# A change to a kernel

A Trainium2 kernel in Tile for eight cores. Each change is traced through the code before it is run; then its result is given, and at the end why.

## The inputs

From the reference program:

~~~python
D_MODEL = 1024
BATCH = 1
SEQ = 1024
DEPTH = 1
MIX_WIDTH = D_MODEL
DIFF_WIDTH = MIX_WIDTH // 2
RET_WIDTH = MIX_WIDTH - DIFF_WIDTH
N_DIFF_HEADS = 4
DIFF_V_DIM = DIFF_WIDTH // N_DIFF_HEADS
DIFF_QK_DIM = DIFF_V_DIM // 2
N_RET_HEADS = 4
RET_V_DIM = RET_WIDTH // N_RET_HEADS
RET_QK_DIM = RET_V_DIM // 2
DIFF_QK_COLS = N_DIFF_HEADS * 2 * DIFF_QK_DIM
RET_QK_COLS = N_RET_HEADS * RET_QK_DIM
SPLIT_SIZES = (DIFF_QK_COLS, DIFF_QK_COLS, DIFF_WIDTH, RET_QK_COLS, RET_QK_COLS, RET_WIDTH, RET_WIDTH)
SPLIT_POINTS = (512, 1024, 1536, 1792, 2048, 2560)
IN_COLS = 3072
ROPE_THETA = 500000.0
ROPE_FRACTION = 4
RET_THETA = 10000.0
Q_BLOCK = 128
RET_CHUNK = 128
N_KEYS = 128
N_EXPERTS = N_KEYS * N_KEYS
PEER_HEADS = 8
PEER_TOPK = 16
PEER_KEY_DIM = 256
PEER_TOKEN_BLOCK = 128
EPS = 1e-6
kernel_name = 'hybrid_diffattn_retnet_peer_encoder'
_drawn_inputs = setup_float32
def setup_float32(seed: int = 0) -> dict:
    key = jax.random.key(0)
    ks = jax.random.split(key, 16)
    f32 = jnp.float32
    nrm = jax.random.normal
    x = nrm(ks[0], (BATCH, SEQ, D_MODEL), f32)
    attn_norm_g = 1.0 + 0.02 * nrm(ks[1], (DEPTH, D_MODEL), f32)
    w_in = nrm(ks[2], (DEPTH, D_MODEL, IN_COLS), f32) * D_MODEL ** -0.5
    diff_lambda = 0.1 * nrm(ks[3], (DEPTH, 4, DIFF_QK_DIM), f32)
    diff_norm_g = 1.0 + 0.02 * nrm(ks[4], (DEPTH, DIFF_V_DIM), f32)
    gammas = 1.0 - jnp.exp2(-5.0 - jnp.arange(N_RET_HEADS, dtype=f32))
    base = jnp.log(-jnp.log(gammas))
    ret_log_decay = base[None, None, :] + 0.05 * nrm(ks[5], (DEPTH, 2, N_RET_HEADS), f32)
    ret_norm_g = 1.0 + 0.02 * nrm(ks[6], (DEPTH, N_RET_HEADS, RET_V_DIM), f32)
    w_out = nrm(ks[7], (DEPTH, MIX_WIDTH, D_MODEL), f32) * MIX_WIDTH ** -0.5
    ffn_norm_g = 1.0 + 0.02 * nrm(ks[8], (DEPTH, D_MODEL), f32)
    peer_w_query = nrm(ks[9], (DEPTH, D_MODEL, PEER_HEADS * PEER_KEY_DIM), f32) * D_MODEL ** -0.5
    peer_sub_keys = nrm(ks[10], (DEPTH, PEER_HEADS, 2, N_KEYS, PEER_KEY_DIM // 2), f32) * (PEER_KEY_DIM // 2) ** -0.5
    peer_u = nrm(ks[11], (DEPTH, N_EXPERTS, D_MODEL), f32) * D_MODEL ** -0.5
    peer_v = nrm(ks[12], (DEPTH, N_EXPERTS, D_MODEL), f32) * PEER_HEADS ** -0.5
    final_norm_g = 1.0 + 0.02 * nrm(ks[13], (D_MODEL,), f32)
    return {'x': x, 'attn_norm_g': attn_norm_g, 'w_in': w_in, 'diff_lambda': diff_lambda,
            'diff_norm_g': diff_norm_g, 'ret_log_decay': ret_log_decay, 'ret_norm_g': ret_norm_g,
            'w_out': w_out, 'ffn_norm_g': ffn_norm_g, 'peer_w_query': peer_w_query,
            'peer_sub_keys': peer_sub_keys, 'peer_u': peer_u, 'peer_v': peer_v,
            'final_norm_g': final_norm_g}
def setup_float32(seed=0):
    import zlib
    import numpy as np
    out = dict(_drawn_inputs(seed))
    spreads = {}
    factors = {'diff_lambda': 5.582,
     'diff_norm_g': 10.19,
     'ret_norm_g': 11.058,
     'ffn_norm_g': 7.558,
     'final_norm_g': 20.765}
    for name, (base, spread) in spreads.items():
        noise = np.random.default_rng([zlib.crc32(name.encode()), seed]).standard_normal(out[name].shape)
        drawn = base * np.exp(spread * noise) if base else spread * noise
        out[name] = __import__('jax').numpy.asarray(drawn.astype(out[name].dtype))
    for name, factor in factors.items():
        out[name] = (out[name] * factor).astype(out[name].dtype)
    return out
def setup_inputs():
    return {k: jnp.asarray(v).astype(jnp.bfloat16) for k, v in setup_float32(0).items()}
~~~

## The kernel

This version passes the check below. Parts that the changes do not touch are left out, as marked.

~~~python
import math
import ml_dtypes
import numpy as np
import concourse.bass as bass
from concourse import mybir
BF = mybir.dt.bfloat16
F32 = mybir.dt.float32
I32 = mybir.dt.int32
ALU = mybir.AluOpType
ACT = mybir.ActivationFunctionType
AX = mybir.AxisListType
RG = [list(range(8))]
PSUM = bass.MemoryType.PSUM
DRAM = bass.MemoryType.DRAM
EPS = 1e-6
PAIRS = [(a, b) for a in range(16) for b in range(16 // (a + 1))]
NPAIR = len(PAIRS)
ND = 6
TD = 16 * ND
NS = 128 - TD
NP = NS // 2
NXB = 5
def input_shard_spec():
    e = (None, ("core_a", "core_b", "hbm"), None)
    return {"x": e}
# ... lines 26 to 53 left out
def kernel(tc, ins, outs):
    nc = tc.nc
    out = outs[0]
    V, S, P, T, Y = nc.vector, nc.scalar, nc.gpsimd, nc.tensor, nc.sync
# ... lines 58 to 68 left out
    MAN = {mybir.EngineType.PE, mybir.EngineType.DVE, mybir.EngineType.Activation}
    def after(inst, prev):
        tc.add_manual_dep(
            inst.ins, prev.ins.name, mybir.DependencyInfo(mybir.DependencyClass.Sync, mybir.DependencyReason.DATA), reason="gate"
        )
    def send(name, dst, src, kind, pat, **kw):
        with tc.collective(replica_groups=RG, shared_outs=[dst], sems=1, stream=name) as cc:
            n = cc.remote_dma_broadcast_einops(dst, src, remote_sem=cc.sems[0], **{kind: pat}, **kw)
            cc.wait_inc(cc.sems[0], n, acquire=[dst])
    with (
        tc.tile_pool(name="keep", bufs=1) as keep,
        tc.tile_pool(name="dram", bufs=1, space=DRAM) as dram,
        tc.tile_pool(name="sm", bufs=2, space=PSUM) as psm,
    ):
        cs = keep.tile([128, 256], BF, name="cs")
        ident, perm = cs[:, 0:128], cs[:, 128:256]
        core = keep.tile([128, 8], F32, name="core")
        lnb = keep.tile([128, 1], F32, name="lnb")
        irow = keep.tile([128, 128 + NPAIR], I32, name="irow")
        row = keep.tile([128, 512], BF, name="row")
        bones = keep.tile([128, 128], F32, name="bones")
        gfs = keep.tile([128, 128], BF, name="gfs")
        utpool = tc.tile_pool(name="utpool", bufs=1, side="right")
        UT = utpool.__enter__().tile([128, 8, 2048], BF, name="UT")
        wq = [keep.tile([128, 8, 256], BF, name=f"wq{h}") for h in range(8)]
        skT = keep.tile([128, 16, 128], BF, name="skT")
        xown = keep.tile([128, 1024], BF, name="xown")
        xm = keep.tile([128, 1024], F32, name="xm")
        xnT = keep.tile([128, 8, 128], BF, name="xnT")
        st = keep.tile([128, 16], F32, name="st")
        V.memset(lnb[:], math.log(0.125))
        S.activation(st[:, 0:1], lnb[:], ACT.Exp)
        nh = keep.tile([128, 1], F32, name="nh")
        V.memset(nh[:], -0.5)
        def powr(y, v):
            P.tensor_tensor(y, v, nh[:], ALU.pow)
        def newton(y, v, n):
            t = keep.tile([128, n], F32, name=f"nt{n}")
            V.tensor_scalar(t[:].bitcast(I32), v.bitcast(I32), 1, None, ALU.logical_shift_right)
            V.tensor_scalar(y.bitcast(I32), t[:].bitcast(I32), -1.0, float(0x5F3759DF), ALU.mult, ALU.add)
            for _ in range(2):
                V.tensor_tensor(t[:], y, y, ALU.mult)
                V.scalar_tensor_tensor(t[:], t[:], -0.5, v, ALU.mult, ALU.mult)
                V.scalar_tensor_tensor(y, t[:], 1.5, y, ALU.add, ALU.mult)
        with (
            tc.tile_pool(name="big", bufs=3, space=PSUM) as pbig,
            tc.tile_pool(name="ph1", bufs=1) as p1,
            tc.tile_pool(name="ph1b", bufs=2) as p1b,
            tc.tile_pool(name="ustage", bufs=6) as ust,
        ):
            Y.dma_start(out=xown[:], in_=x[:, :])
            wqk = p1.tile([128, 8, 2, 128], BF, name="wqk")
            wv = p1.tile([128, 8, 320], BF, name="wv")
            def wload(dst, col, n):
                return Y.dma_start(out=dst, in_=w_in[:, bass.ds(col, n)].rearrange("(t p) c -> p t c", p=128))
            gat = p1.tile([128, 16], BF, name="gat")
# ... lines 125 to 130 left out
            cst = p1.tile([128, 2048], BF, name="cst")
# ... lines 132 to 134 left out
            ld = p1.tile([128, 8], BF, name="ld")
            lamp = p1.tile([128, 256], BF, name="lamp")
            Y.dma_start(out=ld[:], in_=ins["ret_log_decay"].rearrange("a d h -> a (d h)").partition_broadcast(128))
            Y.dma_start(out=lamp[:], in_=ins["diff_lambda"].rearrange("a d h -> a (d h)").partition_broadcast(128))
            with tc.manual_schedule(engines=MAN):
                gatf = p1.tile([128, 8], F32, name="gatf")
                V.tensor_copy(gatf[:], gat[:, 0:8])
                jk0 = p1b.tile([128, 512], BF, name="raw")
                jk1 = p1b.tile([128, 512], BF, name="u1")
# ... lines 144 to 147 left out
                h = p1.tile([128, 1024], BF, name="h")
                V.tensor_scalar(h[:], xown[:], st[:, 3:4], None, ALU.mult)
                ps = psm.tile([128, 8, 128], BF, name="sm")
                for k in range(8):
                    T.transpose(ps[:, k, :], h[:, k * 128 : (k + 1) * 128], ident)
                xT = p1.tile([128, 8, 128], BF, name="xT")
# ... lines 154 to 156 left out
                pw = pbig.tile([128, 1024], F32, name="big")
                for i in range(24):
                    T.matmul(pw[:, 0:512], lhsT=ident, rhs=cst[:, 0:512], start=True, stop=True)
                hT = keep.tile([128, 8, 8, 128], BF, name="hT", tag="xe")
                send("h", hT[:].rearrange("p r k t -> p r (k t)"), xT[:].rearrange("p k t -> p (k t)"), "repeat", "R p f -> S p R f")
                W = 1408
                ldf = p1.tile([128, 8], F32, name="ldf")
                S.activation(ldf[:], ld[:], ACT.Exp)
                tmp8 = p1.tile([128, 2, 4], F32, name="tmp8")
                V.tensor_tensor(tmp8[:], ldf[:].rearrange("p (d h) -> p d h", d=2), core[:, None, 0:4].to_broadcast([128, 2, 4]), ALU.mult)
                lgs = p1.tile([128, 2], F32, name="lgs")
                V.reduce_sum(lgs[:], tmp8[:], axis=AX.X)
                V.tensor_scalar(lgs[:, 0:1], lgs[:, 0:1], -1.0, None, ALU.mult)
                delta_t = p1b.tile([128, 2048], F32, name="pt")
                e1_t = p1b.tile([128, 2048], F32, name="pt")
# ... lines 172 to 176 left out
                D = p1.tile([128, W], BF, name="D")
                wgate = S.activation(D[:], e1, ACT.Exp, bias=lnb[:])
                lprod = p1.tile([128, 2, 64], F32, name="lprod")
                lv = lamp[:].rearrange("p (i j d) -> p i j d", i=2, j=2)
                V.tensor_tensor(lprod[:], lv[:, :, 0], lv[:, :, 1], ALU.mult)
                lam2 = p1.tile([128, 2], F32, name="lam2")
                V.reduce_sum(lam2[:], lprod[:], axis=AX.X)
                S.activation(lam2[:], lam2[:], ACT.Exp)
                nlam = p1.tile([128, 1], F32, name="nlam")
# ... lines 186 to 190 left out
            qd = p1.tile([65, 1024], BF, name="qd")
            kd = p1.tile([65, 1024], BF, name="kd")
            qr = p1.tile([128, 1024], BF, name="qr")
            kr = p1.tile([128, 1024], BF, name="kr")
            P.memset(kd[64:65, :], 1.0)
            VV = p1.tile([128, 8, 324], BF, name="VV")
            snd = p1.tile([128, 8, 320], BF, name="snd")
            P.memset(VV[:, :, 320:321], 1.0)
            nmx = p1.tile([128, 8], BF, name="nmx")
            th = p1.tile([128, 8, 64], BF, name="th")
            krh = p1.tile([128, 512], BF, name="krh")
            Vrh = p1.tile([128, 4, 128], BF, name="Vrh")
            rp = p1.tile([128, 4, 1024], BF, name="rp")
# ... lines 204 to 206 left out
            def proj(w, hf):
                if hf == 0:
                    bigw[w] = pbig.tile([128, 1024], F32, name="big")
# ... lines 210 to 212 left out
                raw = p1b.tile([128, 512], BF, name="raw")
                S.copy(raw[:], ps)
                sl = slice(hf * 512, hf * 512 + 512)
                u1 = p1b.tile([128, 512], BF, name="u1")
                u2 = p1b.tile([128, 512], BF, name="u2")
# ... lines 218 to 220 left out
            def rope(w, hf):
                u1, u2 = ub[w, hf]
                ps2 = psm.tile([128, 512], F32, name="sm")
                T.matmul(ps2[:], lhsT=ident, rhs=u1[:], start=True, stop=False)
                T.matmul(ps2[:], lhsT=perm, rhs=u2[:], start=False, stop=True)
                sl = slice(hf * 512, hf * 512 + 512)
                dd, rr = ((qd, qr), (kd, kr))[w]
                S.copy(dd[0:64, sl], ps2[0:64, :])
                S.copy(rr[64:128, sl], ps2[64:128, :])
            def vproj(t):
                ps = psm.tile([128, 320], F32, name="sm")
                for k in range(8):
                    T.matmul(ps[:], lhsT=hT[:, t, k, :], rhs=wv[:, k, :], start=k == 0, stop=k == 7)
                S.copy(VV[:, t, 0:320], ps[:])
            def rowmax(t):
                ps = pbig.tile([128, 1024], F32, name="big")
                for n in range(2):
                    T.matmul(ps[:, n * 512 : n * 512 + 512], lhsT=qd[0:64, t * 128 : (t + 1) * 128], rhs=kd[0:64, n * 512 : n * 512 + 512], start=True, stop=True)
                V.tensor_reduce(nmx[:, t : t + 1], ps[:], AX.X, ALU.max, negate=True)
            def maxrow(hf):
                psr = psm.tile([1, 512], F32, name="sm")
                for t in range(4):
                    T.matmul(psr[:, t * 128 : (t + 1) * 128], lhsT=nmx[:, hf * 4 + t : hf * 4 + t + 1], rhs=ident, start=True, stop=True)
                S.copy(qd[64:65, hf * 512 : hf * 512 + 512], psr[:])
            pts = []
            def probs(hf, kk):
                ps = pbig.tile([128, 1024], F32, name="big")
                for n in range(2):
                    kt = kk * 2 + n
                    T.matmul(ps[:, n * 512 : n * 512 + 512], lhsT=kd[:, kt * 128 : (kt + 1) * 128], rhs=qd[:, hf * 512 : hf * 512 + 512], start=True, stop=True)
                S.activation(pts[hf][:, 2 * kk : 2 * kk + 2].rearrange("p a b -> p (a b)"), ps[:], ACT.Exp, scale=0.125)
            def pv(hf, tp):
                ps = psm.tile([128, 2, 132], F32, name="sm")
                for i in range(2):
                    for kt in range(8):
                        T.matmul(ps[:, i, 0:129], lhsT=pts[hf][:, kt, (tp * 2 + i) * 128 : (tp * 2 + i + 1) * 128], rhs=VV[:, kt, 192:321], start=kt == 0, stop=kt == 7)
                rs = p1b.tile([128, 2], F32, name="rs")
                V.reciprocal(rs[:], ps[:, :, 128])
                q0 = hf * 4 + tp * 2
                V.tensor_tensor(snd[:, q0 : q0 + 2, 0:128], ps[:, :, 0:128], rs[:, :, None].to_broadcast([128, 2, 128]), ALU.mult)
            def rscore(kt):
                ps = pbig.tile([128, 1024], F32, name="big")
                for n in range(2):
                    T.matmul(ps[:, n * 512 : n * 512 + 512], lhsT=krh[64:128, kt * 128 : (kt + 1) * 128], rhs=qr[64:128, n * 512 : n * 512 + 512], start=True, stop=True)
                o = 384 - kt * 128
                V.tensor_tensor(rp[:, kt], ps[:], D[:, o : o + 1024], ALU.mult)
            def rpv(tq):
                ps = psm.tile([128, 4, 128], F32, name="sm")
                for i in range(4):
                    t = tq * 4 + i
                    for kt in range(4):
                        T.matmul(ps[:, i], lhsT=rp[:, kt, t * 128 : (t + 1) * 128], rhs=Vrh[:, kt], start=kt == 0, stop=kt == 3)
                S.copy(snd[:, tq * 4 : tq * 4 + 4, 128:256], ps[:])
            with tc.manual_schedule(engines=MAN):
# ... lines 275 to 284 left out
                for hf in range(2):
                    ptt = p1b.tile([128, 8, 512], BF, name="pt")
# ... lines 287 to 329 left out
            def gdma(out, in_):
                after(Y.dma_start(out=out, in_=in_), gate)
            for j in range(6):
                ut = ust.tile([128, 1024], BF, name="ut")
                gdma(ut[:], u_in[j * 128 : (j + 1) * 128, :])
                utiles.append(ut)
            wo = p1.tile([128, 8, 1024], BF, name="wo")
# ... lines 337 to 340 left out
            gffb = p1.tile([128, 1024], BF, name="gffb")
# ... lines 342 to 345 left out
            gsl = p1.tile([8, 256], BF, name="gsl")
# ... lines 347 to 350 left out
            sk = p1.tile([128, 16, 128], BF, name="sk", tag="wqk")
            gdma(sk[:], ins["peer_sub_keys"][0].rearrange("h p n d -> n (h p) d"))
            for j in range(6, 8):
                ut = ust.tile([128, 1024], BF, name="ut")
# ... lines 355 to 358 left out
            def utrans(js, eng):
                ps = pbig.tile([128, 2, 8, 128], BF, name="big")
                for i, j in enumerate(js):
                    for k in range(8):
                        T.transpose(ps[:, i, k], utiles[j][:, k * 128 : (k + 1) * 128], ident)
                    (S.copy if eng is S else V.tensor_copy)(UT[:, :, j * 128 : (j + 1) * 128], ps[:, i])
            rcv = p1.tile([128, 8, 320], BF, name="rcv")
            send("a", rcv[:], snd[:], "rearrange", "R p S f -> S p R f")
            gmf = p1.tile([128, 8], F32, name="gmf")
            rv4 = rcv[:].rearrange("p (h m) f -> p h m f", m=2)
            mixt = p1.tile([128, 2048], BF, name="mixt", tag="cst")
            mix = mixt[:, 0:1024].rearrange("p (k t) -> p k t", k=8)
            mixT = mixt[:, 1024:2048].rearrange("p (k t) -> p k t", k=8)
            av = p1.tile([128, 4, 128], F32, name="av")
            ro = p1.tile([128, 4, 128], F32, name="ro")
            rstat = p1.tile([128, 4, 2], F32, name="rstat")
            vv = p1.tile([128, 8], F32, name="vv")
            rr = p1.tile([128, 8], F32, name="rr")
            ssa = p1.tile([128, 4], F32, name="ssa")
            xn = p1.tile([128, 1024], BF, name="xn", tag="h")
            nh4 = nh[:].to_broadcast([128, 4])
            with tc.manual_schedule(engines=MAN):
                V.tensor_scalar(gmf[:, 0:4], gat[:, 8:9].to_broadcast([128, 4]), 1.0 - lam_init, None, ALU.mult)
                V.tensor_scalar(gmf[:, 4:8], gat[:, 12:16], 0.5, None, ALU.mult)
                psx = [pbig.tile([128, 512], F32, name=f"px{n}", tag="big") for n in range(2)]
                def warm(n):
                    for _ in range(n):
                        T.matmul(psx[0][:], lhsT=ident, rhs=wo[:, 0, 0:512], start=True, stop=True)
# ... lines 387 to 392 left out
                for i in range(2):
                    ptt = p1b.tile([128, 4, 1024], BF, name="pt")
# ... lines 395 to 397 left out
                bss = [p1b.tile([128, 6], F32, name=f"bs{hh}", bufs=1) for hh in range(4)]
# ... lines 399 to 402 left out
                for hh in range(4):
                    jk = p1b.tile([128, 512], BF, name="raw")
# ... lines 405 to 412 left out
                ps = psm.tile([128, 4, 128], BF, name="sm")
# ... lines 414 to 424 left out
                def skt(g):
                    ps = psm.tile([128, 8, 128], BF, name="sm")
                    for k in range(8):
                        T.transpose(ps[:, k], sk[:, g * 8 + k], ident)
                    S.copy(skT[:, g * 8 : g * 8 + 8], ps[:])
                def wout(n, k):
                    T.matmul(psx[n][:], lhsT=mixT[:, k], rhs=wo[:, k, n * 512 : n * 512 + 512], start=k == 0, stop=k == 7)
                ps = psm.tile([128, 4, 128], BF, name="sm")
# ... lines 433 to 439 left out
                for n in range(2):
# ... lines 441 to 443 left out
                    if n == 0:
                        jk = p1b.tile([128, 512], BF, name="raw")
                        S.activation(jk[:], xm[:, 0:512], ACT.Square, accum_out=st[:, 4:5])
                jk = p1b.tile([128, 512], BF, name="u1")
# ... lines 448 to 454 left out
                for n in range(2):
                    ps = psm.tile([128, 4, 128], BF, name="sm")
# ... lines 457 to 459 left out
            xef = keep.tile([128, 8, 8, 128], BF, name="xe", tag="xe")
            xe = xef[:].rearrange("p r k t -> p (r k t)")[:, 0 : 64 * TD].rearrange("p (r k t) -> p r k t", r=8, k=8)
            send("x", xe, xnT[:, :, NS:128], "repeat", "R p k t -> S p R k t")
            xnd = dram.tile([NS, 1024], BF, name="xnd")
            Y.dma_start(out=xnd[:], in_=xn[0:NS, :])
            with tc.manual_schedule(engines=MAN):
# ... lines 466 to 468 left out
                ps = psm.tile([128, 128], F32, name="sm")
                T.matmul(ps[:], lhsT=gsl[:, 0:128], rhs=gsl[:, 128:256], start=True, stop=True)
                S.copy(gfs[:], ps[:])
        with (
            tc.tile_pool(name="big2", bufs=2, space=PSUM, reuse_waits="tile") as pbig,
            tc.tile_pool(name="acc", bufs=1, space=PSUM, reuse_waits="tile") as pacc,
            tc.tile_pool(name="ph2", bufs=1, reuse_waits="tile") as p2,
            tc.manual_schedule(engines=MAN | {mybir.EngineType.Pool}),
        ):
            H = p2.tile([128, 16, 8, TD], BF, name="H")
            vsb = p2.tile([128, 16, 1024], BF, name="vsb")
            selT = p2.tile([128, 3, 128], BF, name="selT")
            eid = p2.tile([128, NS], I32, name="eid")
            dots = p2.tile([128, NS], F32, name="dots")
            wd = p2.tile([128, NS, NS], BF, name="wd")
            P.memset(wd[:], 0.0)
            vx = p2.tile([128, 2, 1024], BF, name="vx")
            gfb = p2.tile([NS, 1024], BF, name="gfb")
            Y.dma_start(out=gfb[:], in_=ins["final_norm_g"][None, :].partition_broadcast(NS))
            ugate = []
            def uphase(j, hooks=()):
                hooks = list(hooks)
                ps = pbig.tile([128, 2, 512], F32, name="big")
                for n in range(2):
                    for k in range(8):
                        if k == 4 and hooks:
                            hooks.pop(0)()
                        ugate.append(T.matmul(ps[:, n, 0 : 4 * TD], lhsT=UT[:, k, j * 128 : (j + 1) * 128], rhs=xe[:, n * 4 : n * 4 + 4, k, :], start=k == 0, stop=k == 7))
                    if hooks:
                        hooks.pop(0)()
                S.activation(H[:, j].rearrange("p (n r) t -> p n (r t)", n=2), ps[:, :, 0 : 4 * TD], ACT.Gelu)
            with (
                tc.tile_pool(name="pt1", bufs=1, reuse_waits="tile") as pt1,
                tc.tile_pool(name="pt2", bufs=2, reuse_waits="tile") as pt2,
            ):
                sE = pt1.tile([128, 16, 128], F32, name="sE")
                v16 = pt1.tile([128, 8, 2, 16], F32, name="v16")
                qss = {}
                def query(g):
                    ps = psm.tile([128, 4, 128], F32, name="sm")
                    for i in range(4):
                        hp = g * 4 + i
                        for k in range(8):
                            T.matmul(ps[:, i], lhsT=wq[hp // 2][:, k, hp % 2 * 128 : hp % 2 * 128 + 128], rhs=xnT[:, k], start=k == 0, stop=k == 7)
                    qss[g] = pt2.tile([128, 4, 128], BF, name="qs")
                    S.copy(qss[g][:], ps[:])
                def score(g):
                    ps = pbig.tile([128, 4, 128], F32, name="sc", tag="big")
                    for i in range(4):
                        T.matmul(ps[:, i], lhsT=qss[g][:, i], rhs=skT[:, g * 4 + i], start=True, stop=True)
                    V.scalar_tensor_tensor(
                        sE[:, g * 4 : g * 4 + 4].bitcast(I32), ps[:].bitcast(I32), -128, lane[:, None, :].to_broadcast([128, 4, 128]), ALU.bitwise_and, ALU.bitwise_or
                    )
                def top16(t):
                    sx = [pt2.tile([128, 128], F32, name=f"sx{p}") for p in range(2)]
                    for p in range(2):
                        V.max(v16[:, t, p, 0:8], sE[:, t * 2 + p])
                    for p in range(2):
                        V.match_replace(sx[p][:], v16[:, t, p, 0:8], sE[:, t * 2 + p], -3e38)
                    for p in range(2):
                        V.max(v16[:, t, p, 8:16], sx[p][:])
# ... lines 530 to 545 left out
                idx = pt1.tile([128, 8, 2, 16], I32, name="idx")
                V.tensor_scalar(idx[:], v16[:].bitcast(I32), 127, None, ALU.bitwise_and)
                ixd = [pt1.tile([128, 8, 16, 2], BF, name=f"ix{p}") for p in range(2)]
                cand = pt1.tile([128, 8, NPAIR], F32, name="cand")
# ... lines 550 to 561 left out
                g16 = pt1.tile([128, 8, 16], F32, name="g16")
                for t in range(0, 8, 2):
                    cx = [pt2.tile([128, NPAIR], F32, name=f"cx{i}") for i in range(2)]
# ... lines 565 to 570 left out
                sel = pt1.tile([128, 3, 8, 16], BF, name="sel")
                ge = pt1.tile([128, 8, 16], F32, name="ge")
                V.tensor_tensor(ge[:], g16[:], g16[:, :, 0:1].to_broadcast([128, 8, 16]), ALU.subtract)
                S.activation(ge[:], ge[:], ACT.Exp)
                for j in range(3, 7):
                    uphase(j)
                ab = pt1.tile([128, 2, 8, 16], I32, name="ab")
                V.tensor_scalar(ab[:, 0], g16[:].bitcast(I32), 0xF0, 4, ALU.bitwise_and, ALU.logical_shift_right)
                V.tensor_scalar(ab[:, 1], g16[:].bitcast(I32), 15, None, ALU.bitwise_and)
                abf = pt1.tile([128, 2, 8, 16], BF, name="abf")
# ... lines 581 to 584 left out
                oh2 = pt1.tile([128, 2, 8, 16, 16], BF, name="oh2", tag="sE")
# ... lines 586 to 592 left out
                gs = pt1.tile([128, 8], F32, name="gs")
# ... lines 594 to 603 left out
                ps = psm.tile([128, 3, 128], BF, name="sm")
                for a in range(3):
                    T.transpose(ps[:, a], sel[:, a].rearrange("p h k -> p (h k)"), ident)
                V.tensor_copy(selT[:], ps[:])
            v_in = ins["peer_v"][0][bass.ds(pid * 2048, 2048), :].rearrange("(j p) d -> p j d", p=128)
            xmd = dram.tile([TD, 1024], F32, name="xmd")
            after(Y.dma_start(out=xmd[:], in_=xm[NS:128, :]), ugate[0])
            for j in range(0, 16, 4):
                after(Y.dma_start(out=vsb[:, j : j + 4], in_=v_in[:, j : j + 4]), ugate[0])
            V.scalar_tensor_tensor(eid[:], selT[:, 0, 0:NS], 128.0, selT[:, 1, 0:NS], ALU.mult, ALU.add)
            rep2v = rep2.rearrange("p (a b) -> p a b", b=2)
            grs, gss, abt, ugs, vgs, xbs = {}, {}, {}, {}, {}, {}
            pgc = tc.tile_pool(name="pg", bufs=1, reuse_waits="tile")
            pg = pgc.__enter__()
            psS = pacc.tile([NS, 1024], F32, name="psS")
            v_all = ins["peer_v"][0]
            def xload(i):
                if i >= NP:
                    return
                xbs[i] = p2.tile([128, 2, 1024], BF, name="xb", bufs=NXB)
                Y.dma_start(out=xbs[i][:].rearrange("p a d -> p (a d)"), in_=xnd[2 * i : 2 * i + 2, :].rearrange("(o a) d -> o (a d)", o=1).partition_broadcast(128))
            def gather(i, dst, src):
                for u in range(2):
                    P.indirect_dma_start(
                        out=dst[:, u], out_offset=None, in_=src[:, :],
                        in_offset=bass.IndirectOffsetOnAxis(ap=eid[:, 2 * i + u : 2 * i + u + 1].bitcast(mybir.dt.uint32), axis=0),
                    )
            def gu(i):
                if i < NP:
                    ugs[i] = keep.tile([128, 2, 1024], BF, name=f"ug{i}", tag=f"wq{2 + i % 3}")
                    gather(i, ugs[i], u_all)
            def gv(i):
                if i < NP:
                    vgs[i] = vx if i % 4 == 3 else keep.tile([128, 2, 1024], BF, name=f"vg{i}", tag=f"wq{5 + i % 4}")
                    gather(i, vgs[i], v_all)
            def dot(i):
                if i >= NP:
                    return
                t = 2 * i
                ug, xb = ugs[i], xbs[i]
                V.tensor_tensor(ug[:, 1], ug[:, 1], xb[:, 1], ALU.mult)
                S.activation(ug[:, 1], ug[:, 1], ACT.Copy, accum_out=dots[:, t + 1 : t + 2])
                V.tensor_tensor_reduce(ug[:, 0], ug[:, 0], xb[:, 0], 1.0, 0.0, ALU.mult, ALU.add, dots[:, t : t + 1])
                S.activation(dots[:, t : t + 2], dots[:, t : t + 2], ACT.Gelu)
            def step(i):
                gu(i + 3)
                if 0 <= i < NP:
                    t = 2 * i
                    V.tensor_tensor(wd[:].rearrange("p a b -> p (a b)")[:, t * (NS + 1) : (t + 1) * (NS + 1) + 1 : NS + 1], dots[:, t : t + 2], selT[:, 2, t : t + 2], ALU.mult)
                dot(i + 1)
                xload(i + 1 + NXB)
                gv(i + 2)
                if 1 <= i <= NP:
                    for t in range(2 * i - 2, 2 * i):
                        for n in range(2):
                            T.matmul(psS[:, n * 512 : n * 512 + 512], lhsT=wd[:, t], rhs=vgs[i - 1][:, t % 2, n * 512 : n * 512 + 512], start=t == 0, stop=t == NS - 1)
            def sparse_out():
                z = xm[0:NS, :]
                V.tensor_tensor(z, psS[:], z, ALU.add)
                sf = pg.tile([NS, 4], F32, name="sfs")
                fo = pg.tile([NS, 1024], BF, name="fos", tag="A", bufs=2)
                S.activation(fo[:], z, ACT.Square, accum_out=sf[:, 0:1])
                V.tensor_scalar(sf[:, 1:2], sf[:, 0:1], 1.0 / 1024, EPS, ALU.mult, ALU.add)
                P.tensor_tensor(sf[:, 2:3], sf[:, 1:2], nh[0:NS, :], ALU.pow)
                V.scalar_tensor_tensor(fo[:], z, sf[:, 2:3], gfb[:], ALU.mult, ALU.mult)
                fa = keep.tile([NS, 8, 1024], BF, name="fas", tag="xe")
                send("f2", fa[:], fo[:], "repeat", "R p f -> S p R f")
                Y.dma_start(out=out[0].rearrange("(r a) d -> a r d", a=128)[0:NS], in_=fa[:])
            def onehot(c):
                if c >= ND:
                    return
                A = pg.tile([128, 8, 128, 2], BF, name="A", bufs=2)
                B = pg.tile([128, 8, 128, 2], BF, name="B", bufs=2)
                rb = rep2v[:, None].to_broadcast([128, 8, 128, 2])
                def tokb(src):
                    return src.rearrange("p (t u) -> p t u", u=2)[:, :, None, :].to_broadcast([128, 8, 128, 2])
                tok = slice(NS + c * 16, NS + c * 16 + 16)
                V.tensor_tensor(A[:], rb, tokb(selT[:, 0, tok]), ALU.is_equal)
                V.tensor_tensor(B[:], rb, tokb(selT[:, 1, tok]), ALU.is_equal)
                V.tensor_tensor(B[:], B[:], tokb(selT[:, 2, tok]), ALU.mult)
                abt[c] = (A, B)
            def gates(c):
                if c >= ND:
                    return []
                A, B = abt[c]
                Gs = gss[c] = pg.tile([128, 128, 16], BF, name="Gs", bufs=2)
                def group(q):
                    ps = psm.tile([128, 4, 128], F32, name="sm")
                    for i in range(4):
                        t = q * 4 + i
                        T.matmul(ps[:, i], lhsT=B[:, t // 2, :, t % 2], rhs=A[:, t // 2, :, t % 2], start=True, stop=True)
                    S.copy(Gs[:, :, q * 4 : q * 4 + 4].rearrange("p i t -> p t i"), ps[:])
                return [lambda q=q: group(q) for q in range(4)]
            def gsend(c):
                if c >= ND:
                    return
                Gs = gss[c]
                grs[c] = keep.tile([128, 8, 256], BF, name=f"Gr{c}", tag=f"wq{c % 2}")
                send(f"g{c % 2}", grs[c][:], Gs[:].rearrange("p (s i) t -> p s (i t)", s=8), "rearrange", "R p S f -> S p R f")
            for i in range(NXB):
                xload(i)
            gu(0)
            gv(0)
            gu(1)
            onehot(0)
            uphase(7)
            step(-1)
            uphase(8, gates(0))
            step(0)
            onehot(1)
            uphase(9)
            step(1)
            gsend(0)
            uphase(10, gates(1))
            step(2)
            uphase(11)
            step(3)
            onehot(2)
            gsend(1)
            uphase(12)
# ... lines 724 to 726 left out
            uphase(14)
            step(6)
            uphase(15)
            utpool.__exit__(None, None, None)
            p3c = tc.tile_pool(name="ph3", bufs=1, side="right", reuse_waits="tile")
            p3bc = tc.tile_pool(name="ph3b", bufs=2, side="right", reuse_waits="tile")
            p3, p3b = p3c.__enter__(), p3bc.__enter__()
            xms = p3.tile([128, ND, 128], F32, name="xms")
            Y.dma_start(out=xms[:], in_=xmd[:].rearrange("(c t) (g n) -> (t g) c n", c=ND, g=8))
            yrs, ghs, ccs, psts = {}, {}, {}, {}
            def gh(c):
                if c >= ND:
                    return
                ghs[c] = p3b.tile([128, 16, 8, 16], BF, name="GH")
                g = grs[c][:].rearrange("p r (j t) -> p j r t", t=16)
                for js in (slice(0, 12), slice(12, 16)) if c == 0 else (slice(0, 16),):
                    V.tensor_tensor(ghs[c][:, js], g[:, js], H[:, js, :, c * 16 : c * 16 + 16], ALU.mult)
            def post_a(c):
                z = p3b.tile([128, 128], F32, name="z")
                sf = p3b.tile([128, 4], F32, name="sf")
                ccs[c].wait_inc(ccs[c].sems[1], nc.gpsimd.remote_dma_broadcast_local_sem_inc, acquire=[yrs[c][:]], block_collective=True)
                V.tensor_tensor(z[:], yrs[c][:], xms[:, c], ALU.add)
                jk = p3b.tile([128, 128], BF, name="jkz")
                S.activation(jk[:], z[:], ACT.Square, accum_out=sf[:, 0:1])
                return z, sf
            def post_b(c, z, sf):
                ps = psm.tile([128, 4], F32, name="sm")
                T.matmul(ps[:, 0:1], lhsT=bones[:], rhs=sf[:, 0:1], start=True, stop=True)
                V.tensor_scalar(sf[:, 1:2], ps[:, 0:1], 1.0 / 1024, EPS, ALU.mult, ALU.add)
                powr(sf[:, 2:3], sf[:, 1:2])
                fo = p3b.tile([128, 128], BF, name="fo")
                V.scalar_tensor_tensor(fo[:], z[:], sf[:, 2:3], gfs[:], ALU.mult, ALU.mult)
                fa = p3b.tile([128, 8, 128], BF, name="fa")
                send(f"f{c % 2}", fa[:], fo[:], "repeat", "R p f -> S p R f")
                Y.dma_start(out=out[0].rearrange("(r c t) (g n) -> c t g r n", c=8, t=16, g=8)[NS // 16 + c].rearrange("t g r n -> (t g) r n"), in_=fa[:])
            def vphase(c, hooks):
                ps = pbig.tile([128, 1024], F32, name="big")
                for n in range(2):
                    for j in range(16):
                        if hooks.get((n, j)):
                            hooks[n, j]()
                        if c > 1 and n == 0 and j == 14:
                            post_b(c - 2, *psts[c - 2])
                        T.matmul(ps[:, n * 512 : n * 512 + 512], lhsT=ghs[c][:, j].rearrange("p r t -> p (r t)"), rhs=vsb[:, j, n * 512 : n * 512 + 512], start=j == 0, stop=j == 15)
                if c:
                    psts[c - 1] = post_a(c - 1)
                yp = p3b.tile([128, 1024], BF, name="yp")
                S.copy(yp[:, 0:512], ps[:, 0:512])
                (V.tensor_copy if c == ND - 1 else S.copy)(yp[:, 512:1024], ps[:, 512:1024])
                yrs[c] = p3b.tile([128, 128], BF, name="yr")
                with tc.collective(replica_groups=RG, shared_outs=[yrs[c][:]], shared_ins=[yp[:]], sems=2, stream=f"y{c % 2}") as cc:
                    n = cc.remote_dma_broadcast_einops(
                        yrs[c][:], yp[:], remote_sem=cc.sems[0], local_sem=cc.sems[1], reduce="R (S p) (g n) -> S (p g) n", op=ALU.add, sizes={"S": 8, "g": 8, "p": 16}
                    )
                    cc.wait_inc(cc.sems[0], n, acquire_for_writing=[yp[:]])
                ccs[c] = cc
            def inner(c):
                s0 = 8 + 2 * c
                gt = gates(c + 2)
                def first():
                    gt[0]() if gt else None
                    gh(c + 1)
                def sent():
                    gt[3]() if gt else None
                    gsend(c + 2)
                def second():
                    step(s0)
                    onehot(c + 3)
                def third():
                    step(s0 + 1)
                def fourth():
                    if s0 == NP:
                        sparse_out()
                return {
                    (0, 1): first, (0, 4): gt[1] if gt else None, (0, 7): gt[2] if gt else None, (0, 10): sent,
                    (0, 12): second, (1, 2): third, (1, 13): fourth}
            gh(0)
            step(7)
            for c in range(ND):
                vphase(c, inner(c))
            post_b(ND - 2, *psts[ND - 2])
            post_b(ND - 1, *post_a(ND - 1))
# ... lines 809 to 812 left out
~~~

## The check

Each version is built for the chip and then run in the instruction-level simulator with its race detector on. The run must end, and the outputs must be finite and agree with the reference within bounds. A version can fail by a data race, a semaphore race, a deadlock, NaN or inf, wrong values, a read of memory that it has not written, or a refusal by the build. The simulator fills memory that was never written with NaN and refuses most reads of bytes that still belong to an earlier tile. Tile gives a tile its slot at its first write; tiles of one tag take their slots in the order in which the code first writes them, while other ready work may be reordered; a deadlock over slots is found when the kernel is built. The race detector takes semaphore waits and drains, with what follows from them, as order. Queue order serves between TensorE's matmuls and transposes, except in the row-tile case below; on another engine it does not order a compute instruction's write after an earlier compute instruction's read, whatever the distance. It also counts as data races, when nothing orders them, two engines on one PSUM bank and 32-partition quadrant, reads included; two matmuls from different row tiles of one tiling mode into one bank and quadrant; and two Pool instructions in which different Q7 cores both read or both write the same 16 partitions, the cores being counted from each operand's start partition. A wait on an engine's compute instruction covers its earlier compute instructions. Most reads of SBUF or PSUM bytes last written under another tensor's name are refused, padding included.

## Change 1, to the kernel above

~~~diff
--- before.py
+++ after.py
@@ -15,11 +15,14 @@
 EPS = 1e-6
 PAIRS = [(a, b) for a in range(16) for b in range(16 // (a + 1))]
 NPAIR = len(PAIRS)
-ND = 6
+NCH = 8
+ND = 5
 TD = 16 * ND
-NS = 128 - TD
-NP = NS // 2
-NXB = 5
+NT = 128 - TD
+NP = NT // 2
+NXB = 8
+NUG = 5
+STEPS = ((8, 9, 10), (11, 12, 13), (14, 15, 16, 17), (18, 19, 20), (21, 22, 23), (), (), ())
 def input_shard_spec():
     e = (None, ("core_a", "core_b", "hbm"), None)
     return {"x": e}
@@ -459,9 +462,9 @@
                     (S.copy if n == 0 else V.tensor_copy)(xnT[:, n * 4 : n * 4 + 4], ps[:])
             xef = keep.tile([128, 8, 8, 128], BF, name="xe", tag="xe")
             xe = xef[:].rearrange("p r k t -> p (r k t)")[:, 0 : 64 * TD].rearrange("p (r k t) -> p r k t", r=8, k=8)
-            send("x", xe, xnT[:, :, NS:128], "repeat", "R p k t -> S p R k t")
-            xnd = dram.tile([NS, 1024], BF, name="xnd")
-            Y.dma_start(out=xnd[:], in_=xn[0:NS, :])
+            send("x", xe, xnT[:, :, 0:TD], "repeat", "R p k t -> S p R k t")
+            xnd = dram.tile([NT, 1024], BF, name="xnd")
+            Y.dma_start(out=xnd[:], in_=xn[TD:128, :])
             with tc.manual_schedule(engines=MAN):
                 skt(1)
                 for j in range(13, 16):
@@ -470,21 +473,16 @@
                 T.matmul(ps[:], lhsT=gsl[:, 0:128], rhs=gsl[:, 128:256], start=True, stop=True)
                 S.copy(gfs[:], ps[:])
         with (
-            tc.tile_pool(name="big2", bufs=2, space=PSUM, reuse_waits="tile") as pbig,
-            tc.tile_pool(name="acc", bufs=1, space=PSUM, reuse_waits="tile") as pacc,
+            tc.tile_pool(name="big2", bufs=3, space=PSUM, reuse_waits="tile") as pbig,
             tc.tile_pool(name="ph2", bufs=1, reuse_waits="tile") as p2,
             tc.manual_schedule(engines=MAN | {mybir.EngineType.Pool}),
         ):
             H = p2.tile([128, 16, 8, TD], BF, name="H")
             vsb = p2.tile([128, 16, 1024], BF, name="vsb")
             selT = p2.tile([128, 3, 128], BF, name="selT")
-            eid = p2.tile([128, NS], I32, name="eid")
-            dots = p2.tile([128, NS], F32, name="dots")
-            wd = p2.tile([128, NS, NS], BF, name="wd")
-            P.memset(wd[:], 0.0)
-            vx = p2.tile([128, 2, 1024], BF, name="vx")
-            gfb = p2.tile([NS, 1024], BF, name="gfb")
-            Y.dma_start(out=gfb[:], in_=ins["final_norm_g"][None, :].partition_broadcast(NS))
+            eid = p2.tile([128, NT], I32, name="eid")
+            dots = p2.tile([128, NT], F32, name="dots")
+            gw = p2.tile([128, NT], BF, name="gw")
             ugate = []
             def uphase(j, hooks=()):
                 hooks = list(hooks)
@@ -572,7 +570,7 @@
                 ge = pt1.tile([128, 8, 16], F32, name="ge")
                 V.tensor_tensor(ge[:], g16[:], g16[:, :, 0:1].to_broadcast([128, 8, 16]), ALU.subtract)
                 S.activation(ge[:], ge[:], ACT.Exp)
-                for j in range(3, 7):
+                for j in range(3, 8):
                     uphase(j)
                 ab = pt1.tile([128, 2, 8, 16], I32, name="ab")
                 V.tensor_scalar(ab[:, 0], g16[:].bitcast(I32), 0xF0, 4, ALU.bitwise_and, ALU.logical_shift_right)
@@ -606,17 +604,15 @@
                     T.transpose(ps[:, a], sel[:, a].rearrange("p h k -> p (h k)"), ident)
                 V.tensor_copy(selT[:], ps[:])
             v_in = ins["peer_v"][0][bass.ds(pid * 2048, 2048), :].rearrange("(j p) d -> p j d", p=128)
-            xmd = dram.tile([TD, 1024], F32, name="xmd")
-            after(Y.dma_start(out=xmd[:], in_=xm[NS:128, :]), ugate[0])
+            xmd = dram.tile([128, 1024], F32, name="xmd")
+            after(Y.dma_start(out=xmd[:], in_=xm[:]), ugate[0])
             for j in range(0, 16, 4):
                 after(Y.dma_start(out=vsb[:, j : j + 4], in_=v_in[:, j : j + 4]), ugate[0])
-            V.scalar_tensor_tensor(eid[:], selT[:, 0, 0:NS], 128.0, selT[:, 1, 0:NS], ALU.mult, ALU.add)
+            V.scalar_tensor_tensor(eid[:], selT[:, 0, TD:128], 128.0, selT[:, 1, TD:128], ALU.mult, ALU.add)
             rep2v = rep2.rearrange("p (a b) -> p a b", b=2)
-            grs, gss, abt, ugs, vgs, xbs = {}, {}, {}, {}, {}, {}
+            grs, gss, abt, ugs, xbs = {}, {}, {}, {}, {}
             pgc = tc.tile_pool(name="pg", bufs=1, reuse_waits="tile")
             pg = pgc.__enter__()
-            psS = pacc.tile([NS, 1024], F32, name="psS")
-            v_all = ins["peer_v"][0]
             def xload(i):
                 if i >= NP:
                     return
@@ -630,12 +626,8 @@
                     )
             def gu(i):
                 if i < NP:
-                    ugs[i] = keep.tile([128, 2, 1024], BF, name=f"ug{i}", tag=f"wq{2 + i % 3}")
+                    ugs[i] = keep.tile([128, 2, 1024], BF, name=f"ug{i}", tag=f"wq{3 + i % NUG}")
                     gather(i, ugs[i], u_all)
-            def gv(i):
-                if i < NP:
-                    vgs[i] = vx if i % 4 == 3 else keep.tile([128, 2, 1024], BF, name=f"vg{i}", tag=f"wq{5 + i % 4}")
-                    gather(i, vgs[i], v_all)
             def dot(i):
                 if i >= NP:
                     return
@@ -646,44 +638,27 @@
                 V.tensor_tensor_reduce(ug[:, 0], ug[:, 0], xb[:, 0], 1.0, 0.0, ALU.mult, ALU.add, dots[:, t : t + 1])
                 S.activation(dots[:, t : t + 2], dots[:, t : t + 2], ACT.Gelu)
             def step(i):
-                gu(i + 3)
+                gu(i + NUG - 1)
                 if 0 <= i < NP:
                     t = 2 * i
-                    V.tensor_tensor(wd[:].rearrange("p a b -> p (a b)")[:, t * (NS + 1) : (t + 1) * (NS + 1) + 1 : NS + 1], dots[:, t : t + 2], selT[:, 2, t : t + 2], ALU.mult)
+                    V.tensor_tensor(gw[:, t : t + 2], dots[:, t : t + 2], selT[:, 2, TD + t : TD + t + 2], ALU.mult)
                 dot(i + 1)
                 xload(i + 1 + NXB)
-                gv(i + 2)
-                if 1 <= i <= NP:
-                    for t in range(2 * i - 2, 2 * i):
-                        for n in range(2):
-                            T.matmul(psS[:, n * 512 : n * 512 + 512], lhsT=wd[:, t], rhs=vgs[i - 1][:, t % 2, n * 512 : n * 512 + 512], start=t == 0, stop=t == NS - 1)
-            def sparse_out():
-                z = xm[0:NS, :]
-                V.tensor_tensor(z, psS[:], z, ALU.add)
-                sf = pg.tile([NS, 4], F32, name="sfs")
-                fo = pg.tile([NS, 1024], BF, name="fos", tag="A", bufs=2)
-                S.activation(fo[:], z, ACT.Square, accum_out=sf[:, 0:1])
-                V.tensor_scalar(sf[:, 1:2], sf[:, 0:1], 1.0 / 1024, EPS, ALU.mult, ALU.add)
-                P.tensor_tensor(sf[:, 2:3], sf[:, 1:2], nh[0:NS, :], ALU.pow)
-                V.scalar_tensor_tensor(fo[:], z, sf[:, 2:3], gfb[:], ALU.mult, ALU.mult)
-                fa = keep.tile([NS, 8, 1024], BF, name="fas", tag="xe")
-                send("f2", fa[:], fo[:], "repeat", "R p f -> S p R f")
-                Y.dma_start(out=out[0].rearrange("(r a) d -> a r d", a=128)[0:NS], in_=fa[:])
             def onehot(c):
-                if c >= ND:
+                if c >= NCH:
                     return
                 A = pg.tile([128, 8, 128, 2], BF, name="A", bufs=2)
                 B = pg.tile([128, 8, 128, 2], BF, name="B", bufs=2)
                 rb = rep2v[:, None].to_broadcast([128, 8, 128, 2])
                 def tokb(src):
                     return src.rearrange("p (t u) -> p t u", u=2)[:, :, None, :].to_broadcast([128, 8, 128, 2])
-                tok = slice(NS + c * 16, NS + c * 16 + 16)
+                tok = slice(c * 16, c * 16 + 16)
                 V.tensor_tensor(A[:], rb, tokb(selT[:, 0, tok]), ALU.is_equal)
                 V.tensor_tensor(B[:], rb, tokb(selT[:, 1, tok]), ALU.is_equal)
-                V.tensor_tensor(B[:], B[:], tokb(selT[:, 2, tok]), ALU.mult)
+                V.tensor_tensor(B[:], B[:], tokb(selT[:, 2, tok] if c < ND else gw[:, c * 16 - TD : c * 16 - TD + 16]), ALU.mult)
                 abt[c] = (A, B)
             def gates(c):
-                if c >= ND:
+                if c >= NCH:
                     return []
                 A, B = abt[c]
                 Gs = gss[c] = pg.tile([128, 128, 16], BF, name="Gs", bufs=2)
@@ -695,50 +670,52 @@
                     S.copy(Gs[:, :, q * 4 : q * 4 + 4].rearrange("p i t -> p t i"), ps[:])
                 return [lambda q=q: group(q) for q in range(4)]
             def gsend(c):
-                if c >= ND:
+                if c >= NCH:
                     return
                 Gs = gss[c]
-                grs[c] = keep.tile([128, 8, 256], BF, name=f"Gr{c}", tag=f"wq{c % 2}")
+                grs[c] = keep.tile([128, 8, 256], BF, name=f"Gr{c}", tag=f"wq{c % 3}")
                 send(f"g{c % 2}", grs[c][:], Gs[:].rearrange("p (s i) t -> p s (i t)", s=8), "rearrange", "R p S f -> S p R f")
             for i in range(NXB):
                 xload(i)
-            gu(0)
-            gv(0)
-            gu(1)
+            for i in range(NUG - 1):
+                gu(i)
             onehot(0)
-            uphase(7)
+            uphase(8)
             step(-1)
-            uphase(8, gates(0))
+            uphase(9, gates(0))
             step(0)
             onehot(1)
-            uphase(9)
+            uphase(10)
             step(1)
             gsend(0)
-            uphase(10, gates(1))
             step(2)
-            uphase(11)
+            uphase(11, gates(1))
             step(3)
+            uphase(12)
             onehot(2)
             gsend(1)
-            uphase(12)
             step(4)
             uphase(13)
             step(5)
+            step(6)
             uphase(14)
-            step(6)
+            step(7)
             uphase(15)
             utpool.__exit__(None, None, None)
             p3c = tc.tile_pool(name="ph3", bufs=1, side="right", reuse_waits="tile")
             p3bc = tc.tile_pool(name="ph3b", bufs=2, side="right", reuse_waits="tile")
             p3, p3b = p3c.__enter__(), p3bc.__enter__()
-            xms = p3.tile([128, ND, 128], F32, name="xms")
-            Y.dma_start(out=xms[:], in_=xmd[:].rearrange("(c t) (g n) -> (t g) c n", c=ND, g=8))
+            xms = p3.tile([128, NCH, 128], F32, name="xms")
+            Y.dma_start(out=xms[:], in_=xmd[:].rearrange("(c t) (g n) -> (t g) c n", c=NCH, g=8))
             yrs, ghs, ccs, psts = {}, {}, {}, {}
             def gh(c):
-                if c >= ND:
+                if c >= NCH:
                     return
                 ghs[c] = p3b.tile([128, 16, 8, 16], BF, name="GH")
                 g = grs[c][:].rearrange("p r (j t) -> p j r t", t=16)
+                if c >= ND:
+                    V.tensor_copy(ghs[c][:], g)
+                    return
                 for js in (slice(0, 12), slice(12, 16)) if c == 0 else (slice(0, 16),):
                     V.tensor_tensor(ghs[c][:, js], g[:, js], H[:, js, :, c * 16 : c * 16 + 16], ALU.mult)
             def post_a(c):
@@ -758,7 +735,7 @@
                 V.scalar_tensor_tensor(fo[:], z[:], sf[:, 2:3], gfs[:], ALU.mult, ALU.mult)
                 fa = p3b.tile([128, 8, 128], BF, name="fa")
                 send(f"f{c % 2}", fa[:], fo[:], "repeat", "R p f -> S p R f")
-                Y.dma_start(out=out[0].rearrange("(r c t) (g n) -> c t g r n", c=8, t=16, g=8)[NS // 16 + c].rearrange("t g r n -> (t g) r n"), in_=fa[:])
+                Y.dma_start(out=out[0].rearrange("(r c t) (g n) -> c t g r n", c=8, t=16, g=8)[c].rearrange("t g r n -> (t g) r n"), in_=fa[:])
             def vphase(c, hooks):
                 ps = pbig.tile([128, 1024], F32, name="big")
                 for n in range(2):
@@ -772,7 +749,7 @@
                     psts[c - 1] = post_a(c - 1)
                 yp = p3b.tile([128, 1024], BF, name="yp")
                 S.copy(yp[:, 0:512], ps[:, 0:512])
-                (V.tensor_copy if c == ND - 1 else S.copy)(yp[:, 512:1024], ps[:, 512:1024])
+                (V.tensor_copy if c == NCH - 1 else S.copy)(yp[:, 512:1024], ps[:, 512:1024])
                 yrs[c] = p3b.tile([128, 128], BF, name="yr")
                 with tc.collective(replica_groups=RG, shared_outs=[yrs[c][:]], shared_ins=[yp[:]], sems=2, stream=f"y{c % 2}") as cc:
                     n = cc.remote_dma_broadcast_einops(
@@ -781,31 +758,29 @@
                     cc.wait_inc(cc.sems[0], n, acquire_for_writing=[yp[:]])
                 ccs[c] = cc
             def inner(c):
-                s0 = 8 + 2 * c
                 gt = gates(c + 2)
+                steps = list(STEPS[c])
+                def nxt():
+                    if steps:
+                        step(steps.pop(0))
                 def first():
                     gt[0]() if gt else None
                     gh(c + 1)
                 def sent():
                     gt[3]() if gt else None
                     gsend(c + 2)
+                    nxt()
                 def second():
-                    step(s0)
                     onehot(c + 3)
-                def third():
-                    step(s0 + 1)
-                def fourth():
-                    if s0 == NP:
-                        sparse_out()
                 return {
                     (0, 1): first, (0, 4): gt[1] if gt else None, (0, 7): gt[2] if gt else None, (0, 10): sent,
-                    (0, 12): second, (1, 2): third, (1, 13): fourth}
+                    (0, 12): second, (1, 2): nxt, (1, 6): nxt, (1, 10): nxt,
+                }
             gh(0)
-            step(7)
-            for c in range(ND):
+            for c in range(NCH):
                 vphase(c, inner(c))
-            post_b(ND - 2, *psts[ND - 2])
-            post_b(ND - 1, *post_a(ND - 1))
+            post_b(NCH - 2, *psts[NCH - 2])
+            post_b(NCH - 1, *post_a(NCH - 1))
             p3bc.__exit__(None, None, None)
             p3c.__exit__(None, None, None)
             pgc.__exit__(None, None, None)
~~~

### Trace

1. Diff, in order.
 - Constants: ND 5, TD 80, NCH 8, NT 48, NP 24, NXB 8, NUG 5, and a `STEPS` table.
 - `send("x")` takes tokens 0:80, and `xnd` takes rows 80:128 of `xn`.
 - Pools: `big2` goes to 3 buffers, `acc` goes, and `wd`, `vx`, `gfb` go. `gw` [128,48] BF is new; `eid` and `dots` widen to 48.
 - uphase(7) moves into the `pt1` block.
 - `xmd` and `xms` cover all 128 tokens.
 - `gv`, `psS`, `sparse_out` go. `gu` uses tags wq3..wq7 and `Gr` uses wq0..wq2.
 - `step` writes `gw`. `onehot` reads `selT` for c<5 and `gw` for c>=5.
 - The prologue order, `gh` (copy for c>=5), `vphase`, `inner` and the tail use NCH.

2. Dense tokens. `xe` is the view 64*80 = 5120 of 8192 elements per partition, shaped [8,8,80], and the send source `xnT[:, :, 0:TD]` has the same 8 by 80. uphase's matmul width is 4*80 = 320 fp32, within one bank of 512. H is [16,8,80], and `gh` for c<5 reads columns c*16 to at most 79. Shapes agree.

3. PSUM. `psm` has two one-bank slots (largest tile 2 KiB) and `big2` three slots of 4 KiB, so 2 + 6 = 8 banks. The Trainium skill's PSUM page gives 8 banks per partition. This fits exactly, with `acc` gone.

4. SBUF in the last phase.
 - Printed keep tiles: cs 512, core 32, lnb 32, irow 712 (736 if padded), row 1024, bones 512, gfs 256, wq 32768, skT 4096, xown 2048, xm 4096, xnT 2048, st 64, nh 32, xe 16384 = 64640. UT adds 32768.
 - p2: H 20480, vsb 32768, selT 768, eid 192, dots 192, gw 96, xb 8*4096 = 32768, total 87264.
 - pg: A and B 16384, Gs 8192, total 24576.
 - Sum: 209248 against about 212992 (208 KiB). Keep tiles not counted above (newton's) add a little.
 - The old p2 was 24576+32768+768+128+128+2048+4096+2048+20480 = 87040, and pg held `sfs` too, so growth is about 200 bytes with some 3.7 KiB of room above the printed tiles.
 - The right-side ph3 pools have 32768 freed by UT. They need 4096 for xms plus twice about 9.5 KB, about 23 KB.
 
 No refusal shows.

5. Slots for `ug`: does `gu(i+4)` wait on something later? In step i it takes the tag of ug[i-1], whose last readers came in dot(i-1), issued in step i-2. For i = -1, gu(3) repeats no earlier tag user beyond a preload: the preload does gu(0..3), and step(-1) calls gu(-1+4) = gu(3) again. That second call makes a fresh tile ug3 on tag wq6 while the first ug3 is dropped from the dictionary unread. Does this hang? The first ug3 has only its gather writes, so its release needs nothing later; the second gather follows it. dot(3) reads the second tile. It is redundant but finite.

6. The old count confirms the pattern: formerly gu(0), gu(1), then step(-1) calling gu(2), with no repeat. Now step(0) calls gu(4) (wq7), step(1) gu(5) (wq3, previously ug0, read by dot(0) in step -1), and step(19) gu(23). The last is within NP = 24. All 24 pairs are gathered.

7. `xb`: xload(0..7) fill eight slots. step(-1) issues dot(0) and then xload(8), which takes slot 0 after its readers. step(14) loads xb[23]; afterwards `xload` returns. This is ordered by the tile's release.

8. `Gr` tags: Gr0..Gr2 on wq0..2. Gr3 on wq0 is sent in inner(1) at (0,10), after gh(0) and gh(1) were issued. Gr6 is sent in inner(4), after gh(3) was issued in inner(2). Reuse is after the last reader. `A` and `B` with two buffers: onehot(3) comes at (0,12) of inner(0), and its slot's old reader, gates(1), was issued in the prologue. No slot cycle appears.

9. Who writes `gw` before `onehot` reads it? The write is `V.tensor_tensor(gw[:, t : t + 2], ...)` with t = 2*i in step(i). The read is `gw[:, c * 16 - TD : c * 16 - TD + 16]`.
 - c=5: columns 0:16, steps 0..7.
 - c=6: columns 16:32, steps 8..15.
 - c=7: columns 32:48, steps 16..23.
 
 `second` in inner(c) calls `onehot(c + 3)` at hook (0,12).

10. First trip: the prologue runs steps -1 to 7. inner(2) calls onehot(5), reading steps 0..7, all issued. Middle trip: STEPS[0..2] give 8..10, 11..13, 14..17, so when inner(3) calls onehot(6) at (0,12), steps 8..15 are issued.

11. Last trip: inner(4) calls onehot(7). STEPS[3] = 18,19,20 are done. STEPS[4] = 21,22,23 are popped one per hook: `sent` at (0,10) runs step(21), then (0,12) runs `second`, then (1,2) runs step(22) and (1,6) runs step(23). So onehot(7) is issued when columns 0:44 are written and 44:48 are not.

12. Can anything close it? No memset of `gw` is printed (the `wd` memset went with `wd`), and no other line writes it. A dependency is tracked from earlier accesses, so the read cannot wait on writes traced later; steps 22 and 23 would instead wait behind the read. Both are on the Vector queue under manual scheduling, in the same order. The read is therefore certain.

13. What are those bytes? `gw` lies in ph2, where the closed ph1 pool lay, probably over an earlier tile's bytes; otherwise they are NaN fill. Either way the tensor_tensor multiply into `B` for chunk 7 reads bytes `gw` never received. Any NaN in the product is downstream.

14. The remaining places: `xmd` takes all 128 rows, `xms` splits c=8, t=16, g=8 to partitions (t g) = 128, and the output is indexed `[c]`; these match. The tail runs post_b(6) and post_b(7) after vphase(7), and STEPS[5..7] are empty tuples, so `nxt` does nothing.

15. Weighing: the redundant gu(3) costs time only, and space and banks fit. The one fault is the read of `gw[:, 44:48]` by onehot(7) before steps 22 and 23, met on every schedule. The forecast is a refused read of unwritten memory or of another tile's data.

Verdict before the run: it reads memory that it has not written, or goes out of bounds (chance of passing: 4 in 100).

### Result

The version read memory that it had not written, or went out of bounds.

~~~text
concourse.bass_interp.WorkerFailure: Worker process crashed during simulation: 2 (exit code 1), 5 (exit code 1), 7 (exit code 1), 8 (exit code 1)
Worker 2 raised RuntimeError: Attempt to read data for sbuf tensor gw_1027 (id: 119) accessed memory that's potentially conflicting with
- wo_650 (line 339, id: 84)
(The other workers' errors are in this exception's `raised`, and on stderr.)
~~~

## Trying a fix

Step 11 found it: `gw_1027` is `gw`, and `onehot(7)` in `inner(4)` reads columns 44:48 before steps 22 and 23, so the bytes still belong to `wo_650`. `STEPS` must place all 24 steps no later than the `sent` hook of `inner(4)`; retiming them leaves `onehot` ahead of `gates(7)`.

~~~diff
--- before.py
+++ after.py
@@ -23,5 +23,5 @@
 NXB = 8
 NUG = 5
-STEPS = ((8, 9, 10), (11, 12, 13), (14, 15, 16, 17), (18, 19, 20), (21, 22, 23), (), (), ())
+STEPS = ((8, 9, 10, 11), (12, 13, 14, 15), (16, 17, 18, 19), (20, 21, 22), (23,), (), (), ())
 def input_shard_spec():
     e = (None, ("core_a", "core_b", "hbm"), None)
~~~

Four hooks per phase hold the longest tuple, and step 23 runs at (0, 10) of `inner(4)`, before `second` at (0, 12). Columns 0:48 are then written, and `onehot(6)` still follows step 15. Steps keep their order, so the slots of `ug` and `xb` recycle as before, and no space changes. The remaining risk is a fault in chunks 5 to 7 or the tail, which the crash may have hidden. Chance of passing: 87 in 100.

The patched version passed the check.

The run confirms the retimed `STEPS`; the patched version was not run on a chip. The patch cures the fault by issuing steps 22 and 23 before `onehot(7)`, so that Tile orders the read after their writes. It gives up the later placing of steps 11 to 23, which now run at earlier hooks. "`STEPS` must place all 24 steps" is wrong in its count and too strong. `STEPS` holds only steps 8 to 23, since the prologue runs steps 0 to 7. And `onehot(7)` could instead move after (1, 6) of `inner(4)`, since `gates(7)` is first called in `inner(5)`.

## Why change 1 failed

Tile orders a read only after writes already traced, so no wait can make a read include a write that the code issues later. Before the change, `onehot` took its factor from `selT` in every chunk, and `selT` was written whole before the prologue. A chip would be harmed too: tokens 124 to 127 would get stale bytes as gate weights, by the code's own order.

The trace in hindsight. The forecast was right, and steps 11 and 12 decided it; the recount agrees. Recounted as well: step 4's 209248 bytes, step 5's repeated gu(3) (-1 + 4 = 3), and step 10's steps 0..7 and 8..15. Step 13 hedged between an earlier tile's bytes and NaN fill; the message settles it for an earlier tile. Step 12 speaks only of printed lines, which is enough, since the name `gw` is new in the change. The message does not reach the repeated gu(3), but the patched version has the same preload and `step`, and it passed.

To carry over. When a chunk's input is built up by several hooked steps, list which step writes each column and check that the last one is issued before the hook that reads the whole slice, for the last chunk above all.
